# A change to a kernel

A Trainium2 kernel in Tile for eight cores. Each change is traced through the code before it is run; then its result is given, and at the end why.

## The inputs

From the reference program:

~~~python
D_MODEL = 1024
BATCH = 1
SEQ = 256
DEPTH = 2
HEAD_DIM = 64
ROPE_THETA = 10000.0
RMS_EPS = 1e-6
A_HEADS = 8
A_KV = 1
A_WINDOW = 128
A_QBLOCK = 128
B_HEADS = 8
B_KV = 2
CMP_LEN = 32
CMP_STRIDE = 16
CMP_HIDDEN = 256
SLC_LEN = 64
SLC_TOPN = 8
WIN_LEN = 512
B_QBLOCK = 128
FORCE_BONUS = 1e4
C_HEADS = 16
MOBA_BLOCK = 256
MOBA_TOPK = 3
C_QBLOCK = 32
A_QW = A_HEADS * HEAD_DIM
A_KVW = A_KV * HEAD_DIM
B_QW = B_HEADS * HEAD_DIM
B_KVW = B_KV * HEAD_DIM
B_GATEW = 3 * B_HEADS
C_W = C_HEADS * HEAD_DIM
EVEN_SIZES = (A_QW, A_KVW, A_KVW, A_QW, B_QW, B_KVW, B_KVW, B_KVW, B_KVW, B_KVW, B_KVW, B_GATEW, B_QW)
EVEN_WIDTH = A_QW + 2 * A_KVW + A_QW + B_QW + 6 * B_KVW + B_GATEW + B_QW
EVEN_OUT = A_QW + B_QW
ODD_SIZES = (C_W, C_W, C_W, C_W)
ODD_WIDTH = 4 * C_W
N_EVEN = (DEPTH + 1) // 2
N_ODD = DEPTH // 2
kernel_name = "hybrid_swa_nsa_moba_adaln_trunk"
_drawn_inputs = setup_float32
def setup_float32(seed: int = 0) -> dict:
    key = jax.random.key(0)
    ks = jax.random.split(key, 20)
    nrm = lambda k, shape, sc: jax.random.normal(k, shape, jnp.float32) * sc
    d = D_MODEL
    fl = CMP_LEN * HEAD_DIM
    return {
        "x": nrm(ks[0], (BATCH, SEQ, d), 1.0),
        "c": nrm(ks[1], (BATCH, d), 1.0),
        "w_ada": nrm(ks[2], (DEPTH, d, 3 * d), 0.5 * d ** -0.5),
        "b_ada": nrm(ks[3], (DEPTH, 3 * d), 0.01),
        "norm_g": 1.0 + nrm(ks[4], (DEPTH, d), 0.02),
        "w_in_even": nrm(ks[5], (N_EVEN, d, EVEN_WIDTH), d ** -0.5),
        "a_sinks": nrm(ks[6], (N_EVEN, A_HEADS), 0.5),
        "cmp_pe_k": nrm(ks[7], (N_EVEN, CMP_LEN, HEAD_DIM), 0.1),
        "cmp_w1_k": nrm(ks[8], (N_EVEN, fl, CMP_HIDDEN), fl ** -0.5),
        "cmp_w2_k": nrm(ks[9], (N_EVEN, CMP_HIDDEN, HEAD_DIM), CMP_HIDDEN ** -0.5),
        "cmp_pe_v": nrm(ks[10], (N_EVEN, CMP_LEN, HEAD_DIM), 0.1),
        "cmp_w1_v": nrm(ks[11], (N_EVEN, fl, CMP_HIDDEN), fl ** -0.5),
        "cmp_w2_v": nrm(ks[12], (N_EVEN, CMP_HIDDEN, HEAD_DIM), CMP_HIDDEN ** -0.5),
        "w_out_even": nrm(ks[13], (N_EVEN, EVEN_OUT, d), EVEN_OUT ** -0.5),
        "w_in_odd": nrm(ks[14], (N_ODD, d, ODD_WIDTH), d ** -0.5),
        "w_out_odd": nrm(ks[15], (N_ODD, C_W, d), C_W ** -0.5),
        "final_g": 1.0 + nrm(ks[16], (d,), 0.02),
    }
def setup_float32(seed=0):
    import zlib
    import numpy as np
    out = dict(_drawn_inputs(seed))
    spreads = {}
    factors = {'b_ada': 8.0,
     'norm_g': 8.0,
     'a_sinks': 8.0,
     'cmp_pe_k': 8.0,
     'cmp_w1_k': 4.694,
     'cmp_w2_k': 4.795,
     'cmp_pe_v': 8.0,
     'final_g': 2.865}
    for name, (base, spread) in spreads.items():
        noise = np.random.default_rng([zlib.crc32(name.encode()), seed]).standard_normal(out[name].shape)
        drawn = base * np.exp(spread * noise) if base else spread * noise
        out[name] = __import__('jax').numpy.asarray(drawn.astype(out[name].dtype))
    for name, factor in factors.items():
        out[name] = (out[name] * factor).astype(out[name].dtype)
    return out
def setup_inputs():
    return {k: jnp.asarray(v).astype(jnp.bfloat16) for k, v in setup_float32(0).items()}
~~~

## The kernel

This version passes the check below. Parts that the changes do not touch are left out, as marked.

~~~python
import numpy as np
import ml_dtypes
from concourse import mybir
import concourse.bass as bass
DT = mybir.dt
F32, F16, BF = DT.float32, DT.float16, DT.bfloat16
ALU = mybir.AluOpType
ACTF = mybir.ActivationFunctionType
AX = mybir.AxisListType
GROUPS = [list(range(8))]
NEG = -1e30
EPS = 1e-6
NULL = -1e20
def _run(chains):
    heap = [(t, n, g) for n, (t, g) in enumerate(chains)]
    while heap:
        heap.sort(key=lambda e: (e[0], e[1]))
        t, n, g = heap.pop(0)
        try:
            heap.append((t + next(g), n, g))
        except StopIteration:
            pass
# ... lines 23 to 54 left out
def kernel(tc, ins, outs):
# ... lines 56 to 63 left out
    pidv = nc.vector.partition_id()
    pidt = nc.tensor.partition_id()
    with tc.sbuf_pool(name="sb", bufs=1) as sb, \
# ... lines 67 to 71 left out
        def S(shape, dt, name):
            return sb.tile(shape, dt, name=name)
        def bank(pool, dt, name):
            n = 512 if dt == F32 else 1024
            tag = {id(pp): "pp", id(pt): "pt", id(pq): "pq"}[id(pool)]
            return pool.tile([128, n], dt, name=name, tag=tag)
        V, A, P, T = nc.vector, nc.scalar, nc.gpsimd, nc.tensor
# ... lines 79 to 82 left out
        pida = nc.scalar.partition_id()
# ... lines 84 to 86 left out
        def heat(n):
            for _ in range(n):
                T.matmul(warm[:], wsrc[:, 0:128], wsrc[:], start=True, stop=True)
        SYNC = mybir.DependencyInfo(mybir.DependencyClass.Sync, mybir.DependencyReason.SCHED_ONLY)
        gate = {}
        def gated(key, eng, fn):
            gate.setdefault(key, []).append((eng, fn))
        def release(key, after=None):
            trig = after
            for eng, fn in gate.pop(key, []):
                o, i_ = fn()
                d = eng.dma_start(out=o, in_=i_)
                tc.add_manual_dep(d.ins, (trig or cc.last_trigger).ins.name, SYNC, reason="loads behind the exchange")
        sy = nc.sync
        idb = S([128, 128], BF, "idb")
# ... lines 102 to 108 left out
        sy.dma_start(out=c_sb[:], in_=ins["c"][0, :].rearrange("(p k) -> p k", k=8))
        o, i_ = adasrc(0, 0)
        nc.scalar.dma_start(out=o, in_=i_)
        sy.dma_start(out=idb[:], in_=itab[:, :])
        sy.dma_start(out=rw[0:16, :], in_=ins["norm_g"].rearrange("l (k p) -> (l k) p", p=128))
        sy.dma_start(out=rw[16:22, :], in_=ins["b_ada"].rearrange("l (j p) -> (l j) p", p=128))
# ... lines 115 to 117 left out
        sy.dma_start(out=x_sb[:, 1, :], in_=ins["x"][0, 128:256, :])
        A.activation(tanh0[:], wsrc[:, bass.ds(pida, 1)], ACTF.Tanh)
        w0 = S([128, 8, 387], BF, "w0")
# ... lines 121 to 127 left out
        for a in ((0, 64, kof), (64, 64, vof)):
            o, i_ = w0src(*a)
            sy.dma_start(out=o, in_=i_)
        rp = S([128, 256], F32, "rp")
        sy.dma_start(out=rp[:], in_=rtb[:, :])
        for a in ((128, 64, pid * 64), (192, 64, pid * 64 + 1152)):
            gated("E0", sy, lambda a=a: w0src(*a))
        w1c = S([128, 2, 16, 64], BF, "w1c")
        w2c = S([128, 64], BF, "w2c")
        for i, n in enumerate("kv"):
            gated("E0", P, lambda i=i, n=n: (rw[22 + 16 * i:38 + 16 * i, :],
                                            ins["cmp_pe_" + n][0, :, :].flatten().rearrange("(m p) -> m p", p=128)))
            gated("E0", sy, lambda i=i, n=n: (w1c[:, i, :, :], ins["cmp_w1_" + n][0, :, :].rearrange("(m p) h -> p m h", p=128)))
        bt = S([128, bnp.shape[1]], BF, "bt")
        for i, n in enumerate("kv"):
            gated("E0", sy, lambda i=i, n=n: (w2c[64 * i:64 * i + 64, :], ins["cmp_w2_" + n][0, :, :]))
        snk = S([128, 1], BF, "snk")
        gated("E0", sy, lambda: (snk[:], ins["a_sinks"][0, :].partition_broadcast(128)))
        ft = S([128, fnp.shape[1]], F32, "ft")
        gated("E0", sy, lambda: (bt[:], btab[:, :]))
        for a in ((256, 64, pid * 64 + 2456), (320, 64, pid * 64 + 640), (384, 3, pid * 3 + 2432)):
            gated("E0", sy, lambda a=a: w0src(*a))
        for h in range(2):
            gated("EK", sy, lambda h=h: adasrc(1, h))
        gated("EK", sy, lambda: (ft[:], ftab[:, :]))
        wo0 = S([128, 8, 128], BF, "wo0")
        weo = ins["w_out_even"]
        w1 = S([128, 8, 4, 128], BF, "w1")
        def w1src(j):
            return (w1[:, :, j, :], ins["w_in_odd"][0, :, bass.ds(pid * 128 + 1024 * j, 128)].rearrange("(k p) c -> p k c", p=128))
        for j in range(2):
            gated("EK", sy, lambda j=j: w1src(j))
# ... lines 160 to 166 stand in the diff
        gated("E2", sy, lambda: (fg[:], ins["final_g"][:].partition_broadcast(128)))
        rope = rp[:].rearrange("p (t r d) -> p t r d", t=2, r=2)
        idf = ft[:, 0:128]
        mprev, mdiag, mdiag2 = bt[:, 0:128], bt[:, 128:256], bt[:, 128:384]
        mcmp = bt[:, 384:416]
        def rtab(t, i, u, a=0, b=64):
            return rope[:, t, i, a:b].unsqueeze(1).broadcast_to([128, u, b - a])
        idh = S([128, 128], F16, "idh")
        P.tensor_copy(idh[:], idb[:])
        onesb = S([128, 1], BF, "onesb")
        P.memset(onesb[:], 1.0)
        onesf = S([128, 128], F32, "onesf")
        P.memset(onesf[:], 1.0)
        def rsqrt(y, parts, n):
            m = wk.tile([128, 1], F32, name="rq_m" + n)
            d = wk.tile([128, 8], F32, name="rq_d" + n)
            u = wk.tile([128, 1], F32, name="rq_u" + n)
            w = wk.tile([128, 1], F32, name="rq_w" + n)
            V.tensor_scalar(d[:], parts, 0.25, 256.0 * EPS, ALU.mult, ALU.add, accum_out=m[:])
            yield 200
            V.tensor_scalar(u[:].bitcast(DT.int32), m[:].bitcast(DT.int32), -0.5, 0x5F3759DF, ALU.mult, ALU.add)
# ... lines 188 to 190 left out
            V.scalar_tensor_tensor(u[:], w[:], -3.0, u[:], ALU.add, ALU.mult)
# ... lines 192 to 194 left out
            V.scalar_tensor_tensor(y, w[:], -12.0, u[:], ALU.add, ALU.mult)
# ... lines 196 to 199 left out
        f0s = S([128, 3], F32, "f0s")
        f0 = S([128, 8, 3], F32, "f0")
# ... lines 202 to 207 left out
        e2s = [S([128, 128], F16, f"e2s{i}") for i in range(2)]
        e2 = [S([128, 8, 128], F16, f"e2{i}") for i in range(2)]
        ess = [S([128, 1], F32, f"ess{i}") for i in range(2)]
        es = [S([128, 8, 1], F32, f"es{i}") for i in range(2)]
        e3s = [S([128, 128], F16, f"e3s{i}") for i in range(2)]
        e3 = [S([128, 8, 128], F16, f"e3{i}") for i in range(2)]
        e4s = [S([128, 128], F16, f"e4s{i}") for i in range(2)]
        e4 = [S([128, 8, 128], F16, f"e4{i}") for i in range(2)]
        ets = [S([128, 1], F32, f"ets{i}") for i in range(2)]
        et = [S([128, 8, 1], F32, f"et{i}") for i in range(2)]
        P.memset(ecs[:], 0.0)
        P.memset(ecs[0:16, 80:82], 0.25)
        for i in range(2):
            P.memset(eks[i][:, 192:194], 1.0)
        g4 = S([128, 2, 4], F32, "g4")
# ... lines 223 to 230 stand in the diff
             tc.manual_schedule(engines={E.PE, E.DVE, E.Activation, E.Pool}):
            sems = list(cc.sems)
            def gather(dst, src, pat="R p f -> S p R f"):
                s = sems.pop(0)
                n = cc.remote_dma_broadcast_einops(dst[:], src[:], remote_sem=s, repeat=pat)
                cc.wait_inc(s, n, acquire=[dst[:]])
            ct = S([128, 8], F32, "ct")
            A.activation(ct[:], c_sb[:], ACTF.Tanh, scale=0.5)
            V.tensor_scalar(ct[:], ct[:], 0.5, 0.5, ALU.mult, ALU.add)
# ... lines 240 to 244 left out
            rc = S([128, 22], F32, "rc")
            last = {}
            def ada(l, dst):
                for _ in adamm(l, dst, 8):
                    pass
            def adamm(l, dst, cutk):
                ps = bank(pp if l else pq, F32, f"ada{l}")
                for k in range(8):
                    if k == cutk:
                        yield
                    for j in range(3):
                        last["ada"] = T.matmul(ps[:, 2 * j:2 * j + 2], wada[l][:, k, 128 * j:128 * j + 128], ch[:, k, :],
                                 start=k == 0 and j == 0, stop=k == 7, skip_group_check=True)
                pv = ps[:, 0:6].rearrange("p (j t) -> p j t", t=2)
                tm = S([128, 3], F32, f"adat{l}")
                last["tm"] = V.tensor_tensor(tm[:], pv[:, :, 0], rc[:, 16 + 3 * l:19 + 3 * l], ALU.add)
                V.tensor_tensor(dst[:], pv[:, :, 1], tm[:], ALU.add)
                yield
            xt = S([128, 8, 256], BF, "xt")
# ... lines 264 to 307 left out
            e0f = e0[:].rearrange("p r j -> p (r j)")
            sh0 = S([128, 8], F16, "sh0")
# ... lines 310 to 334 left out
            def proj(p, lo, hi, ks=range(8), each=None):
                n = hi - lo
                for k in ks:
                    for i in range(2):
                        for h in (hh, hl):
                            T.matmul(p[:, n * i:n * i + n], h[:, k, 128 * i:128 * i + 128], w0[:, k, lo:hi],
                                     start=k == 0 and i == 0 and h is hh, stop=k == 7 and h is hl, skip_group_check=True)
            proj(pk, 0, 128)
            A.copy(swb[:, 0:128], swp[:, 0:128])
            proj(pqq, 128, 256, range(6))
            prk = S([128, 2, 128], F32, "prk")
            for i in range(2):
                V.scalar_tensor_tensor(prk[:, i, 0:64], pk[:, 128 * i:128 * i + 64], rs0[:, i:i + 1], swb[:, 0:64], ALU.mult, ALU.add)
            t1 = S([128, 2, 64], F32, "k1")
# ... lines 349 to 352 left out
            V.tensor_tensor(t1[:], prk[:, :, 0:64], rope[:, 0], ALU.mult)
            V.tensor_tensor(t2[:, :, 32:64], prk[:, :, 0:32], rope[:, 1, :, 32:64], ALU.mult)
            V.tensor_tensor(rr[:], t1[:], t2[:], ALU.add)
            V.tensor_copy(skk[:, :, 0:64], rr[:])
            skl = V.tensor_tensor(skk[:, :, 64:128], rr[:], skk[:, :, 0:64], ALU.subtract)
            for i in range(2):
                V.scalar_tensor_tensor(eks[i][:, 128:192], pk[:, 128 * i + 64:128 * i + 128], rs0[:, i:i + 1], swb[:, 64:128], ALU.mult, ALU.add)
            tk = bank(pt, F16, "tk")
            for i in range(2):
                T.transpose(tk[:, 128 * i:128 * i + 128], skk[:, i, :], idh[:])
            ekc = V.tensor_copy(eks[0][:, 0:128], tk[:, 0:128])
            V.tensor_copy(eks[1][:, 0:128], tk[:, 128:256])
            for i in range(2):
                gather(ek[i], eks[i])
            release("EK", ekc)
            proj(pqq, 128, 256, (6, 7))
            swq = bank(pp, F32, "swq")
            for k in range(8):
                T.matmul(swq[:, 0:128], sh0[:, k:k + 1].broadcast_to([128, 128]), w0[:, k, 128:256], start=k == 0, stop=k == 7)
            A.copy(swb[:, 128:256], swq[:, 0:128])
            rps2 = bank(pt, BF, "rps2")
# ... lines 374 to 390 stand in the diff
            tqs = []
            def tqcopy(i):
                A.activation(TQ[:, i].rearrange("p u d -> p (u d)"), tqs[i][:, 0:512], ACTF.Copy, scale=0.125)
            for i in range(2):
                V.scalar_tensor_tensor(prq[:, i].rearrange("p u d -> p (u d)"), pqq[:, 128 * i:128 * i + 128],
                                       rs0[:, i:i + 1], swb[:, 128:256], ALU.mult, ALU.add)
            for i in range(2):
                q1 = wk.tile([128, 2, 64], F32, name="q1")
                q2 = wk.tile([128, 2, 64], F32, name="q2")
                qr = wk.tile([128, 2, 64], F32, name="qr")
                P.tensor_tensor(q1[:], prq[:, i], rtab(0, i, 2), ALU.mult)
                V.tensor_tensor(q2[:, :, 0:32], prq[:, i, :, 32:64], rtab(1, i, 2, 0, 32), ALU.mult)
                V.tensor_tensor(q2[:, :, 32:64], prq[:, i, :, 0:32], rtab(1, i, 2, 32, 64), ALU.mult)
                V.tensor_tensor(qr[:], q1[:], q2[:], ALU.add)
                A.copy(st[:, i, :, 0:64], qr[:])
                A.copy(st[:, i, :, 128:192], qr[:])
                V.tensor_tensor(st[:, i, :, 64:128], qr[:], st[:, i, :, 0:64], ALU.subtract)
                ps = bank(pt, F16, f"tq0{i}")
# ... lines 409 to 415 stand in the diff
            ez = S([128, 2, 131], F32, "ez")
            snkf = S([128, 2], F32, "snkf")
            F = {}
            V.tensor_copy(snkf[:, 0:1], snk[:])
            V.tensor_scalar(snkf[:, 1:2], snk[:], -1.0, None, ALU.mult)
            def zevac():
                A.copy(swb[:, 256:387], swz[:, 0:131])
                for i in range(2):
                    A.activation(prz[:, i, :], pz[:, 131 * i:131 * i + 131], ACTF.Copy, scale=rs0[:, i:i + 1])
                P.tensor_tensor(prz[:], prz[:], swb[:, 256:387].unsqueeze(1).broadcast_to([128, 2, 131]), ALU.add)
            def zgate():
                A.activation(ez[:], prz[:], ACTF.Tanh, scale=0.5)
# ... lines 428 to 439 stand in the diff
            hx = S([128, 15], F32, "hx")
            hg = S([128, 2, 15], F16, "hg")
            nmc = S([128, 2], F32, "nmc")
            pc = S([128, 32], F16, "pc")
            pcT = S([16, 256], F16, "pcT")
            dc = S([128, 2], F32, "dc")
            vps = bank(pt, F16, "vps")
            for i in range(2):
                T.transpose(vps[0:64, 128 * i:128 * i + 128],
                            ek[i][:, bass.ds(sq4 + 1, 1), 128:192].rearrange("p o f -> p (o f)"), idh[:])
# ... lines 450 to 461 stand in the diff
            def scoreS(i):
                nk = 128 * (i + 1)
                st0[i]["S"] = sS = bank(pp, F32, f"sS{i}")
                st0[i]["sv3"] = sv3 = sS[:, 0:2 * nk].rearrange("p (b k) -> p b k", b=2)
                for kb in (range(i, -1, -1)):
                    o = sv3[:, :, 128 * kb:128 * kb + 128]
                    if kb == i:
                        T.matmul(o, idb[:], mdiag2, start=True, stop=False, skip_group_check=True)
                    for t in range(2):
                        T.matmul(o, TQ[:, i, 2 + t, :], ek[kb][:, bass.ds(sq4 + 2, 2), 0:128],
                                 start=False, stop=t == 1, skip_group_check=True)
                st0[i]["nm"] = wk.tile([128, 3], F32, name="nm")
                st0[i]["pr"] = wk.tile([128, 3, 256], F16, name="pr")
                st0[i]["esk"] = wk.tile([128, 1], F32, name="esk")
            def scoreA(i):
                st0[i]["A"] = sA = bank(pp, F32, f"sA{i}")
                first = True
                for kb in range(i + 1):
                    o = slice(128 * kb, 128 * kb + 128)
                    T.matmul(sA[:, o], idb[:], mdiag if kb == i else mprev, start=first, stop=False, skip_group_check=True)
                    first = False
                    for t in range(2):
                        T.matmul(sA[:, o], TQ[:, i, t, :], ek[kb][:, 0, 0:128], start=False, stop=t == 1, skip_group_check=True)
            def redS(i):
                V.tensor_reduce(st0[i]["nm"][:, 0:2], st0[i]["sv3"], AX.X, ALU.max, negate=True)
            def redA(i):
                nm = st0[i]["nm"]
                V.tensor_reduce(nm[:, 2:3], st0[i]["A"][:, 0:128 * (i + 1)], AX.X, ALU.max, negate=True)
                V.tensor_scalar(nm[:, 2:3], nm[:, 2:3], snkf[:, 1:2], None, ALU.min)
            def expS(i):
                for b in range(2):
                    A.activation(st0[i]["pr"][:, b, 0:128 * (i + 1)], st0[i]["sv3"][:, b, :], ACTF.Exp, bias=st0[i]["nm"][:, b:b + 1])
            def expA(i):
                nm = st0[i]["nm"]
                A.activation(st0[i]["pr"][:, 2, 0:128 * (i + 1)], st0[i]["A"][:, 0:128 * (i + 1)], ACTF.Exp, bias=nm[:, 2:3])
                A.activation(st0[i]["esk"][:], nm[:, 2:3], ACTF.Exp, bias=snkf[:, 0:1])
            def ptr(i, bs):
                if "tp" not in st0[i]:
                    st0[i]["tp"] = bank(pt, F16, f"tp{i}")
                    st0[i]["pT"] = wk.tile([128, 6, 128], F16, name="pT")
                for b in bs:
                    for kb in range(i + 1):
                        n = b * (i + 1) + kb
                        T.transpose(st0[i]["tp"][:, 128 * n:128 * n + 128], st0[i]["pr"][:, b, 128 * kb:128 * kb + 128], idh[:])
            def pcopy(i, e, lo, hi):
                nk = 128 * (i + 1)
                e(st0[i]["pT"][:, lo * (i + 1):hi * (i + 1), :].rearrange("p k q -> p (k q)"), st0[i]["tp"][:, nk * lo:nk * hi])
            def pvmm(i):
                st0[i]["pv"] = pv = bank(pp, F32, f"pv{i}")
                for b in range(3):
                    for kb in range(i + 1):
                        v = ek[kb][:, 0, 128:193] if b == 2 else \
                            ek[kb][:, bass.ds(sq4 + 2 + b, 1), 128:193].rearrange("p o f -> p (o f)")
                        T.matmul(pv[:, 65 * b:65 * b + 65], st0[i]["pT"][:, b * (i + 1) + kb, :], v,
                                 start=b == 0 and kb == 0, stop=kb == i, skip_group_check=True)
            def norm(i):
                pvv = st0[i]["pv"][:, 0:195].rearrange("p (b d) -> p b d", b=3)
                den = wk.tile([128, 3], F32, name="den")
                V.tensor_copy(den[:, 0:2], pvv[:, 0:2, 64])
                V.tensor_tensor(den[:, 2:3], pvv[:, 2, 64:65], st0[i]["esk"][:], ALU.add)
                V.reciprocal(den[:], den[:])
                V.tensor_tensor(den[:], den[:], g4[:, i, 1:4], ALU.mult)
                st0[i]["o3"] = o3 = wk.tile([128, 3, 64], F32, name="o3")
                V.tensor_tensor(o3[:], pvv[:, :, 0:64], den[:].unsqueeze(2).broadcast_to([128, 3, 64]), ALU.mult)
                V.tensor_tensor(o3[:, 1, :], o3[:, 0, :], o3[:, 1, :], ALU.add)
            def fin(i):
                o3 = st0[i]["o3"]
                V.scalar_tensor_tensor(o3[:, 1, :], pcv[:, i, 0:64], dc[:, i:i + 1], o3[:, 1, :], ALU.mult, ALU.add)
                ob = wk.tile([128, 128], F16, name="ob")
                V.tensor_tensor(ob[:].rearrange("p (b d) -> p b d", b=2), o3[:, 1:3, :], sz[:, i], ALU.mult)
                op = bank(pt, F16, f"op{i}")
# ... lines 533 to 549 stand in the diff
            T.matmul(kp[0:15, 64:128], hg[64:128, 0, :], w2c[64:128, :], start=True, stop=True, skip_group_check=True)
            V.tensor_copy(ecs[0:64, 0:15], kp[0:64, 0:15])
            V.tensor_copy(ecs[0:15, 16:80], kp[0:15, 64:128])
# ... lines 553 to 576 stand in the diff
                for t in range(2):
                    for r in range(4):
                        T.matmul(sC[:, 16 * i:16 * i + 16], TQ[:, i, 2 + t, :],
# ... lines 580 to 594 stand in the diff
                    T.matmul(pvc[:, 65 * i:65 * i + 65], pcT[:, 128 * i:128 * i + 128],
# ... lines 596 to 713 stand in the diff
                    yield 100
                s = bank(pp, F32, f"s1{i}")
# ... lines 716 to 744 stand in the diff
                pv = bank(pp, F32, f"pw{i}")
                for h in range(2):
                    for kb in range(i + 1):
                        T.matmul(pv[:, 65 * h:65 * h + 65], pT[:, h * (i + 1) + kb, :], va1[:, kb, h, :],
                                 start=h == 0 and kb == 0, stop=kb == i, skip_group_check=True)
                yield 350
                pvv = pv[:, 0:130].rearrange("p (b d) -> p b d", b=2)
                den = wk.tile([128, 2], F32, name="den1")
                V.reciprocal(den[:], pvv[:, :, 64])
                yield 200
                o2 = wk.tile([128, 128], F16, name="o2")
                for h in range(2):
                    V.scalar_tensor_tensor(o2[:, 64 * h:64 * h + 64], pvv[:, h, 0:64], den[:, h:h + 1],
                                           sz1[:, 64 * h:64 * h + 64], ALU.mult, ALU.mult)
                yield 350
                op = bank(pt, F16, f"oq{i}")
                T.transpose(op[:, 0:128], o2[:], idh[:])
                yield 250
# ... lines 763 to 768 stand in the diff
                A.copy(x1r[:, i, :], xps[:, 0:128])
                yield 1200
                yq = bank(pp, F32, f"y1{i}")
                for r in range(8):
                    T.matmul(yq[:, 0:128], e3[i][:, r, :], wog[:, r, :], start=r == 0, stop=r == 7)
                yield 700
                V.tensor_tensor(x2[:, i, :], yq[:, 0:128], x1r[:, i, :], ALU.add)
                V.tensor_tensor(e4s[i][:], x2[:, i, :], fg[:], ALU.mult)
                s2 = wk.tile([128, 128], F32, name="s2")
                A.activation(s2[:], x2[:, i, :], ACTF.Square, accum_out=ets[i][:])
                gather(et[i], ets[i])
                gather(e4[i], e4s[i])
                yield 1500
# ... lines 782 to 787 stand in the diff
~~~

## The check

Each version is built for the chip and then run in the instruction-level simulator with its race detector on. The run must end, and the outputs must be finite and agree with the reference within bounds. A version can fail by a data race, a semaphore race, a deadlock, NaN or inf, wrong values, a read of memory that it has not written, or a refusal by the build. The simulator fills memory that was never written with NaN and refuses most reads of bytes that still belong to an earlier tile. Tile gives a tile its slot at its first write; tiles of one tag take their slots in the order in which the code first writes them, while other ready work may be reordered; a deadlock over slots is found when the kernel is built. The race detector takes semaphore waits and drains, with what follows from them, as order. Queue order serves between TensorE's matmuls and transposes, except in the row-tile case below; on another engine it does not order a compute instruction's write after an earlier compute instruction's read, whatever the distance. It also counts as data races, when nothing orders them, two engines on one PSUM bank and 32-partition quadrant, reads included; two matmuls from different row tiles of one tiling mode into one bank and quadrant; and two Pool instructions in which different Q7 cores both read or both write the same 16 partitions, the cores being counted from each operand's start partition. A wait on an engine's compute instruction covers its earlier compute instructions. Most reads of SBUF or PSUM bytes last written under another tensor's name are refused, padding included.

## Change 1, to the kernel above

~~~diff
--- before.py
+++ after.py
@@ -160,7 +160,7 @@
         gated("EC", sy, lambda: (wo0[0:64, :, :], weo[0, 512:1024, :].rearrange("(r p) c -> p r c", p=64)))
         gated("EC", sy, lambda: (wo0[64:128, :, :], weo[0, 0:512, :].rearrange("(r p) c -> p r c", p=64)))
         gated("EC", sy, lambda: w1src(2))
-        gated("E1", sy, lambda: w1src(3))
+        gated("EC", sy, lambda: w1src(3))
         wo1 = S([128, 8, 128], BF, "wo1")
         gated("E2", sy, lambda: (wo1[:], ins["w_out_odd"][0, :, :].rearrange("(r p) c -> p r c", p=128)))
         fg = S([128, 128], BF, "fg")
@@ -223,8 +223,6 @@
         P.memset(g4[:], 1.0)
         va1 = S([128, 2, 2, 65], F16, "va1")
         P.memset(va1[:, :, :, 64:65], 1.0)
-        qp = S([128, 2, 2, 128], F16, "qp")
-        P.memset(qp[:], 0.0)
         E = mybir.EngineType
         bufs = [e0, f0, ec] + ek + e1 + e2 + es + e3 + e4 + et
         with tc.collective(replica_groups=GROUPS, sems=len(bufs), shared_outs=[b[:] for b in bufs]) as cc, \
@@ -374,17 +372,14 @@
             T.transpose(rps2[:, 0:54], rw[:], idb[0:54, 0:54])
             peT = S([128, 32], BF, "peT")
             A.copy(peT[:], rps2[:, 22:54])
-            pz = bank(pp, F32, "pz")
-            proj(pz, 256, 387)
-            swz = bank(pp, F32, "swz")
-            for k in range(8):
-                T.matmul(swz[:, 0:131], sh0[:, k:k + 1].broadcast_to([128, 128]), w0[:, k, 256:387], start=k == 0, stop=k == 7)
             hp = bank(pq, F32, "hp")
             for n in range(2):
                 for m in range(16):
                     T.matmul(hp[64 * n:64 * n + 64, 0:15], w1c[:, n, m, :],
                              peT[:, 16 * n + m:16 * n + m + 1].broadcast_to([128, 15]),
                              start=m == 0, stop=False, skip_group_check=True)
+            pz = bank(pp, F32, "pz")
+            proj(pz, 256, 387, range(3))
             st = S([128, 2, 2, 192], F16, "st")
             TQ = S([128, 2, 4, 128], F16, "TQ")
             prq = S([128, 2, 2, 64], F32, "prq")
@@ -409,7 +404,7 @@
                 for n, (u, o) in enumerate([(0, 0), (0, 64), (1, 0), (1, 64)]):
                     T.transpose(ps[:, 128 * n:128 * n + 128], st[:, i, u, o:o + 128], idh[:])
                 tqs.append(ps)
-                if i == 0:
+                if i:
                     tqcopy(0)
             sz = S([128, 2, 2, 64], F32, "sz")
             prz = S([128, 2, 131], F32, "prz")
@@ -428,12 +423,13 @@
                 P.tensor_scalar(ez[:], ez[:], 0.5, 0.5, ALU.mult, ALU.add)
                 P.tensor_copy(g4[:, :, 0:3], ez[:, :, 128:131])
                 P.tensor_tensor(sz[:].rearrange("p i b d -> p i (b d)"), prz[:, :, 0:128], ez[:, :, 0:128], ALU.mult)
+            P.tensor_scalar(w1[:, :, 0, :], w1[:, :, 0, :], 0.125, None, ALU.mult)
             own = S([128, 5], F32, "own")
             gate0, gate1, G1 = own[:, 0:1], own[:, 1:2], own[:, 4:5]
             xot = S([128, 256], F32, "xot")
             shb = S([128, 512], F16, "shb")
             wog = S([128, 8, 128], F16, "wog")
-            cT = S([128, 2, 128], F16, "cT")
+            cTs = [S([128, 128], F16, f"cT{n}") for n in range(2)]
             sv = pidv // 4 * 4
             sq4 = pidt // 4 * 4
             hu = S([128, 15], F32, "hu")
@@ -450,12 +446,12 @@
             for i in range(2):
                 for e in range(2):
                     src = ek[i][0:64, bass.ds(sv + 1, 1), 0:128].rearrange("p o (s e) -> p (o s) e", e=2)[:, :, e]
-                    V.tensor_copy(cT[64 * e:64 * e + 64, 0, 64 * i:64 * i + 64], src)
+                    V.tensor_copy(cTs[0][64 * e:64 * e + 64, 64 * i:64 * i + 64], src)
             for e in range(2):
-                A.copy(cT[64 * e:64 * e + 64, 1, :], vps[0:64, 0:256].rearrange("p (s e) -> p s e", e=2)[:, :, e])
+                A.copy(cTs[1][64 * e:64 * e + 64, :], vps[0:64, 0:256].rearrange("p (s e) -> p s e", e=2)[:, :, e])
             for n in range(2):
                 for m in range(16):
-                    T.matmul(hp[64 * n:64 * n + 64, 0:15], w1c[:, n, m, :], cT[:, n, m:m + 113:8],
+                    T.matmul(hp[64 * n:64 * n + 64, 0:15], w1c[:, n, m, :], cTs[n][:, m:m + 113:8],
                              start=False, stop=m == 15, skip_group_check=True)
             tqcopy(1)
             st0 = [{}, {}]
@@ -533,17 +529,18 @@
                 T.transpose(op[:, 0:128], ob[:], idh[:])
                 A.copy(e1s[i][:], op[:, 0:128])
                 gather(e1[i], e1s[i])
-            scoreA(0)
-            zevac()
+            swz = bank(pp, F32, "swz")
+            for k in range(8):
+                T.matmul(swz[:, 0:131], sh0[:, k:k + 1].broadcast_to([128, 128]), w0[:, k, 256:387], start=k == 0, stop=k == 7)
+            proj(pz, 256, 387, range(3, 8))
             A.activation(hu[:], hp[:, 0:15], ACTF.Square)
             V.scalar_tensor_tensor(hu[:], hu[:], 1.0 / 0.044715, hp[:, 0:15], ALU.add, ALU.mult)
-            scoreS(0)
             A.activation(hu[:], hu[:], ACTF.Tanh, scale=0.7978845608028654 * 0.044715)
-            redA(0)
             V.scalar_tensor_tensor(hx[:], hu[:], 1.0, hp[:, 0:15], ALU.add, ALU.mult)
-            zgate()
             V.tensor_scalar(hg[:, 0, :], hx[:], 0.5, None, ALU.mult)
             V.scalar_tensor_tensor(hg[:, 1, :], hx[:], 0.5, hg[:, 0, :], ALU.mult, ALU.subtract)
+            zevac()
+            zgate()
             kp = bank(pq, F32, "kp")
             for t in range(2):
                 T.matmul(kp[0:64, 0:15], w2c[0:64, :], hg[0:64, t, :], start=t == 0, stop=t == 1, skip_group_check=True)
@@ -553,24 +550,19 @@
             ecl = V.tensor_tensor(ecs[64:128, 0:15], kp[0:64, 0:15], ecs[0:64, 0:15], ALU.subtract)
             gather(ec, ecs)
             release("EC", ecl)
+            scoreS(0)
+            scoreA(0)
             redS(0)
+            redA(0)
+            expS(0)
+            expA(0)
             scoreS(1)
             scoreA(1)
-            expA(0)
+            ptr(0, (0, 1, 2))
             redS(1)
-            expS(0)
-            ptr(0, (2, 0, 1))
-            ada1 = adamm(1, f0s, 4)
-            next(ada1)
+            pcopy(0, A.copy, 0, 1)
+            pcopy(0, V.tensor_copy, 1, 3)
             redA(1)
-            pcopy(0, V.tensor_copy, 2, 3)
-            pcopy(0, A.copy, 0, 2)
-            pvmm(0)
-            expS(1)
-            expA(1)
-            norm(0)
-            next(ada1)
-            gather(f0, f0s)
             sC = bank(pq, F32, "sC")
             T.matmul(sC[:, 0:32], idb[:], mcmp, start=True, stop=False, skip_group_check=True)
             for i in range(2):
@@ -580,15 +572,19 @@
                                  ec[:, bass.ds(sq4 + r, 1), 0:16].rearrange("p o f -> p (o f)"),
                                  start=False, stop=t == 1 and r == 3, skip_group_check=True)
             V.tensor_reduce(nmc[:], sC[:, 0:32].rearrange("p (i c) -> p i c", i=2), AX.X, ALU.max, negate=True)
+            pvmm(0)
+            expS(1)
             for i in range(2):
                 A.activation(pc[:, 16 * i:16 * i + 16], sC[:, 16 * i:16 * i + 16], ACTF.Exp, bias=nmc[:, i:i + 1])
-            ptr(1, (0, 1, 2))
-            pcopy(1, V.tensor_copy, 1, 3)
-            pcopy(1, A.copy, 0, 1)
+            expA(1)
+            norm(0)
+            ada1 = adamm(1, f0s, 4)
+            next(ada1)
             tpc = bank(pt, F16, "tpc")
             for i in range(2):
                 T.transpose(tpc[0:16, 128 * i:128 * i + 128], pc[:, 16 * i:16 * i + 16], idh[:])
             V.tensor_copy(pcT[:], tpc[0:16, 0:256])
+            ptr(1, (0, 1, 2))
             pvc = bank(pq, F32, "pvc")
             for i in range(2):
                 for r in range(4):
@@ -596,118 +592,111 @@
                              ec[0:16, bass.ds(sq4 + r, 1), 16:81].rearrange("p o f -> p (o f)"),
                              start=i == 0 and r == 0, stop=r == 3, skip_group_check=True)
             pcv = pvc[:, 0:130].rearrange("p (i d) -> p i d", i=2)
-            pvmm(1)
+            pcopy(1, A.copy, 0, 3)
             V.reciprocal(dc[:], pcv[:, :, 64])
             V.tensor_tensor(dc[:], dc[:], g4[:, :, 0], ALU.mult)
+            pvmm(1)
             fin(0)
+            next(ada1)
+            gather(f0, f0s)
             norm(1)
             fin(1)
-            release("E1")
-            def side():
-                f0f = f0[:].rearrange("p r j -> p (r j)")
-                sh1 = S([128, 8], F16, "sh1")
-                V.tensor_copy(sh1[:], f0f[:, 0:8])
-                V.tensor_copy(own[:, 1:2], f0f[:, bass.ds(pidv + 16, 1)])
-                V.tensor_copy(own[:, 2:3], f0f[:, bass.ds(pidv + 8, 1)])
-                V.tensor_copy(own[:, 0:1], e0f[:, bass.ds(pidv + 16, 1)])
-                V.tensor_copy(own[:, 3:4], rc[:, bass.ds(pidv + 8, 1)])
-                yield 500
-                V.scalar_tensor_tensor(G1, own[:, 2:3], 1.0, own[:, 3:4], ALU.add, ALU.mult)
-                A.copy(xot[:], xt[:, bass.ds(pida, 1), :].rearrange("p o f -> p (o f)"))
-                dg = S([128, 128], F32, "dg")
-                V.tensor_scalar(dg[:], idf, gate1, None, ALU.mult)
-                F["f"] = 1
-                yield 1
-                gps = bank(pp, F32, "gps")
-                T.matmul(gps[:, 0:128], onesf[:], dg[:], start=True, stop=True)
-                yield 700
-                gr = S([128, 128], F32, "gr")
-                A.copy(gr[:], gps[:, 0:128])
-                shp = bank(pp, F32, "shp")
-                for j in range(4):
-                    while j == 3 and "x11" not in F:
-                        yield 100
+            x1 = S([128, 2, 128], F32, "x1")
+            x1r = S([128, 2, 128], F32, "x1r")
+            rs1 = S([128, 2], F32, "rs1")
+            x2 = S([128, 2, 128], F32, "x2")
+            qkT = [S([128, 256], F16, f"qkT{i}") for i in range(2)]
+            F = {}
+            A.copy(xot[:], xt[:, bass.ds(pida, 1), :].rearrange("p o f -> p (o f)"))
+            V.tensor_copy(own[:, 0:1], e0f[:, bass.ds(pidv + 16, 1)])
+            V.tensor_copy(own[:, 3:4], rc[:, bass.ds(pidv + 8, 1)])
+            f0f = f0[:].rearrange("p r j -> p (r j)")
+            sh1 = S([128, 8], F16, "sh1")
+            V.tensor_copy(sh1[:], f0f[:, 0:8])
+            V.tensor_copy(own[:, 2:3], f0f[:, bass.ds(pidv + 8, 1)])
+            V.scalar_tensor_tensor(G1, own[:, 2:3], 1.0, own[:, 3:4], ALU.add, ALU.mult)
+            V.tensor_copy(own[:, 1:2], f0f[:, bass.ds(pidv + 16, 1)])
+            dg = S([128, 128], F32, "dg")
+            V.tensor_scalar(dg[:], idf, gate1, None, ALU.mult)
+            gr = S([128, 128], F32, "gr")
+            shp = bank(pp, F32, "shp")
+            def shpart(js):
+                for j in js:
                     for k in range(8):
                         T.matmul(shp[:, 128 * j:128 * j + 128], sh1[:, k:k + 1].broadcast_to([128, 128]), w1[:, k, j, :],
                                  start=k == 0, stop=k == 7)
-                    yield 600
-                A.copy(shb[:], shp[:])
-                F["shb"] = 1
-                while "es1" not in F:
-                    yield 100
-                for r in range(8):
-                    P.tensor_tensor(wog[:, r, :], wo1[:, r, :], gr[:], ALU.mult)
-            def post0(i):
-                while "f" not in F:
-                    yield 100
+            def outp0(i):
                 yp = bank(pp, F32, f"yp{i}")
                 for r in range(8):
                     T.matmul(yp[:, 0:128], wo0[:, r, :], e1[i][:, r, :], start=r == 0, stop=r == 7)
-                yield 700
                 V.scalar_tensor_tensor(x1[:, i, :], yp[:, 0:128], gate0, xot[:, 128 * i:128 * i + 128], ALU.mult, ALU.add)
-                V.tensor_scalar(e2s[i][:], x1[:, i, :], G1, None, ALU.mult)
+                e2op = V.tensor_scalar(e2s[i][:], x1[:, i, :], G1, None, ALU.mult)
                 sqb = wk.tile([128, 128], BF, name="sqb")
                 A.activation(sqb[:], x1[:, i, :], ACTF.Square)
                 gather(e2[i], e2s[i])
-                F["x1%d" % i] = 1
-                if i:
-                    release("E2")
-                yield 450
                 ssp = bank(pq, F32, f"ssp{i}")
                 T.matmul(ssp[:, 0:1], sqb[:], onesb[:], start=True, stop=True)
-                yield 250
-                V.tensor_copy(ess[i][:], ssp[:, 0:1])
-                yield 200
+                A.copy(ess[i][:], ssp[:, 0:1])
                 gather(es[i], ess[i])
-                F["es%d" % i] = 1
-                yield 1000
-                yield from layer1(i)
-            x1 = S([128, 2, 128], F32, "x1")
-            kT = [S([128, 128], F16, f"kT{i}") for i in range(2)]
-            x1r = S([128, 2, 128], F32, "x1r")
-            rs1 = S([128, 2], F32, "rs1")
-            x2 = S([128, 2, 128], F32, "x2")
-            def layer1(i):
-                nk = 128 * (i + 1)
+                return e2op
+            shpart((0, 1))
+            outp0(0)
+            e2op = outp0(1)
+            release("E2", e2op)
+            gps = bank(pp, F32, "gps")
+            T.matmul(gps[:, 0:128], onesf[:], dg[:], start=True, stop=True)
+            A.copy(gr[:], gps[:, 0:128])
+            shpart((2, 3))
+            A.copy(shb[:], shp[:])
+            heat(2)
+            pjs = []
+            ms = {}
+            def rs(i):
+                ms[i] = yield from rsqrt(rs1[:, i:i + 1], es[i][:].rearrange("p r o -> p (r o)"), "y")
+            def inproj(i):
                 pj = bank(pp, F32, f"pj{i}")
                 for k in range(8):
                     T.matmul(pj[:], e2[i][:, k, :], w1[:, k].rearrange("p j c -> p (j c)"), start=k == 0, stop=False, skip_group_check=True)
-                m = yield from rsqrt(rs1[:, i:i + 1], es[i][:].rearrange("p r o -> p (r o)"), "y")
+                sd = wk.tile([128, 1], F32, name="sd")
+                P.tensor_scalar(sd[:], ms[i], rs1[:, i:i + 1], 1.0 / 256, ALU.mult, ALU.mult)
+                dgs = wk.tile([128, 128], F16, name="dgs")
+                P.tensor_scalar(dgs[:], idh[:], sd[:], None, ALU.mult)
+                T.matmul(pj[:, 256:512], dgs[:], shb[:, 256:512], start=False, stop=True, skip_group_check=True)
+                pjs.append(pj)
+            _run([(0, rs(0)), (700, rs(1))])
+            inproj(0)
+            inproj(1)
+            def layer1(i):
+                nk = 128 * (i + 1)
+                pj = pjs[i]
                 sc = rs1[:, i:i + 1]
-                while "shb" not in F:
-                    yield 100
-                sd = wk.tile([128, 1], F32, name="sd")
-                V.scalar_tensor_tensor(sd[:], m, 1.0 / 256, sc, ALU.mult, ALU.mult)
-                yield 200
-                dgs = wk.tile([128, 128], F16, name="dgs")
-                V.tensor_scalar(dgs[:], idh[:], sd[:], None, ALU.mult)
-                yield 200
-                T.matmul(pj[:], dgs[:], shb[:], start=False, stop=True, skip_group_check=True)
-                yield 450
-                pu = pj[:, 0:256].rearrange("p (u d) -> p u d", u=4)
                 t1 = wk.tile([128, 4, 64], F32, name="u1")
                 t2 = wk.tile([128, 4, 64], F32, name="u2")
                 qe = wk.tile([128, 4, 64], F32, name="qe")
-                A.activation(qe[:], pu, ACTF.Copy, scale=sc)
-                yield 350
-                P.tensor_tensor(t1[:], qe[:], rtab(0, i, 4), ALU.mult)
+                V.scalar_tensor_tensor(qe[:].rearrange("p u d -> p (u d)"), pj[:, 0:256], sc, shb[:, 0:256], ALU.mult, ALU.add)
+                P.tensor_tensor(t1[:, 0:2], qe[:, 0:2], rtab(0, i, 2), ALU.mult)
+                yield 330
+                V.tensor_tensor(t1[:, 2:4], qe[:, 2:4], rtab(0, i, 2), ALU.mult)
                 V.tensor_tensor(t2[:, :, 0:32], qe[:, :, 32:64], rtab(1, i, 4, 0, 32), ALU.mult)
                 V.tensor_tensor(t2[:, :, 32:64], qe[:, :, 0:32], rtab(1, i, 4, 32, 64), ALU.mult)
                 p1 = wk.tile([128, 128], F32, name="p1")
                 A.activation(va1[:, i, :, 0:64], pj[:, 256:384].rearrange("p (h d) -> p h d", h=2), ACTF.Copy, scale=sc)
+                A.activation(p1[:], pj[:, 384:512], ACTF.Copy, scale=sc)
                 F["v%d" % i] = 1
-                yield 800
+                ez = wk.tile([128, 128], F32, name="ez1")
+                sz1 = wk.tile([128, 128], F32, name="sz1")
+                A.activation(ez[:], p1[:], ACTF.Tanh, scale=0.5)
+                P.tensor_scalar(ez[:], ez[:], 0.5, 0.5, ALU.mult, ALU.add)
+                P.tensor_tensor(sz1[:], p1[:], ez[:], ALU.mult)
+                yield 700
                 qk = wk.tile([128, 256], F16, name="qk")
                 V.tensor_tensor(qk[:].rearrange("p (u d) -> p u d", u=4), t1[:], t2[:], ALU.add)
-                A.activation(p1[:], pj[:, 384:512], ACTF.Copy, scale=sc)
                 yield 400
                 qps = bank(pt, F16, f"qt{i}")
                 for h in (1, 0):
                     T.transpose(qps[:, 128 * h:128 * h + 128], qk[:, 128 * h:128 * h + 128], idh[:])
-                yield 250
-                A.activation(qp[0:64, 0, i, :], qps[0:64, 0:128], ACTF.Copy, scale=0.125)
-                V.tensor_scalar(qp[64:128, 1, i, :], qps[64:128, 0:128], 0.125, None, ALU.mult)
-                V.tensor_copy(kT[i][:], qps[:, 128:256])
+                yield 200
+                V.tensor_copy(qkT[i][:], qps[:, 0:256])
                 F["k%d" % i] = 1
                 yield 300
                 while i and "k0" not in F:
@@ -716,29 +705,23 @@
                 s3 = s[:, 0:2 * nk].rearrange("p (h k) -> p h k", h=2)
                 T.matmul(s3[:, :, nk - 128:nk], idb[:], mdiag2, start=True, stop=False, skip_group_check=True)
                 for h in range(2):
+                    p = slice(64 * h, 64 * h + 64)
                     for kb in range(i + 1):
-                        T.matmul(s3[:, h, 128 * kb:128 * kb + 128], qp[:, h, i, :], kT[kb][:], start=False, stop=True, skip_group_check=True)
+                        T.matmul(s3[:, h, 128 * kb:128 * kb + 128], qkT[i][p, 0:128], qkT[kb][p, 128:256],
+                                 start=False, stop=True, skip_group_check=True)
                 yield 400
                 nm = wk.tile([128, 2], F32, name="nm1")
                 V.tensor_reduce(nm[:], s3, AX.X, ALU.max, negate=True)
                 yield 400 + 250 * i
                 pr = wk.tile([128, 2, 256], F16, name="pr1")
-                tp = bank(pt, F16, f"tq{i}")
                 pT = wk.tile([128, 4, 128], F16, name="pT1")
                 for h in range(2):
                     A.activation(pr[:, h, 0:nk], s3[:, h, :], ACTF.Exp, bias=nm[:, h:h + 1])
-                    yield 300
+                    yield 250
+                    tp = bank(pt, F16, f"tq{i}{h}")
                     for kb in range(i + 1):
-                        n = h * (i + 1) + kb
-                        T.transpose(tp[:, 128 * n:128 * n + 128], pr[:, h, 128 * kb:128 * kb + 128], idh[:])
-                yield 250
-                ez = wk.tile([128, 128], F32, name="ez1")
-                A.activation(ez[:], p1[:], ACTF.Tanh, scale=0.5)
-                sz1 = wk.tile([128, 128], F32, name="sz1")
-                P.tensor_scalar(ez[:], ez[:], 0.5, 0.5, ALU.mult, ALU.add)
-                P.tensor_tensor(sz1[:], p1[:], ez[:], ALU.mult)
-                V.tensor_copy(pT[:, 0:i + 1, :].rearrange("p k q -> p (k q)"), tp[:, 0:nk])
-                A.copy(pT[:, i + 1:2 * (i + 1), :].rearrange("p k q -> p (k q)"), tp[:, nk:2 * nk])
+                        T.transpose(tp[:, 128 * kb:128 * kb + 128], pr[:, h, 128 * kb:128 * kb + 128], idh[:])
+                    (A.copy if h else V.tensor_copy)(pT[:, h * (i + 1):(h + 1) * (i + 1), :].rearrange("p k q -> p (k q)"), tp[:, 0:nk])
                 yield 300 + 150 * i
                 while i and "v0" not in F:
                     yield 100
@@ -763,6 +746,9 @@
                 A.copy(e3s[i][:], op[:, 0:128])
                 yield 250
                 gather(e3[i], e3s[i])
+                if i == 0:
+                    for r in range(8):
+                        P.tensor_tensor(wog[:, r, :], wo1[:, r, :], gr[:], ALU.mult)
                 xps = bank(pq, F32, f"x1rp{i}")
                 T.transpose(xps[:, 0:128], x1[:, i, :], idf)
                 yield 250
@@ -782,6 +768,7 @@
                 rf = wk.tile([128, 1], F32, name="rf")
                 yield from rsqrt(rf[:], et[i][:].rearrange("p r o -> p (r o)"), "z")
                 fo = S([128, 8, 128], BF, f"fo{i}")
-                V.tensor_scalar(fo[:], e4[i][:], rf[:], None, ALU.mult)
+                V.tensor_scalar(fo[:, 0:5, :], e4[i][:, 0:5, :], rf[:], None, ALU.mult)
+                A.activation(fo[:, 5:8, :], e4[i][:, 5:8, :], ACTF.Copy, scale=rf[:])
                 sy.dma_start(out=out[0, 128 * i:128 * i + 128, :], in_=fo[:].rearrange("p r c -> p (r c)"))
-            _run([(0, side()), (1500, post0(0)), (2300, post0(1))])
+            _run([(0, layer1(0)), (1700, layer1(1))])
~~~

### Trace

1. Hunks in order, without judgement.
- w1src(3) moves from key "E1" to "EC".
- qp, a zeroed [128,2,2,128] F16 tile, is removed.
- pz (tag pp) starts with k 0..2 after hp's first half. swz moves later.
- tqcopy(0) runs at i=1.
- Pool scales w1[:, :, 0, :] by 0.125. cT splits into two tiles.
- swz and pz k 3..7 move after `fin`'s definition. zevac and zgate follow hg.
- scoreS, scoreA, exps, ptr, pcopy, sC, pvmm, norm and ada1 are reordered. The f0 gather moves after fin(0).
- side/post0 become straight code: shpart, outp0, gps, heat(2), rs and inproj.
- layer1 uses qkT[i] [128,256] F16, and its score matmuls take 64-partition slices into s. Each head gets its own tp bank. wog is written after the i=0 e3 gather.
- The final scale is split between VectorE and ScalarE.

2. w1 loads. Is every column block loaded before use? Blocks 0 and 1 are gated under "EK", 2 and 3 under "EC", and `release("EC", ecl)` still stands. With `release("E1")` removed, no entry keyed "E1" remains in the printed lines. shpart((2, 3)) and inproj read the same tile w1, so tracked dependencies cover the DMA. The gate holds.

3. Scaling. `P.tensor_scalar(w1[:, :, 0, :], ..., 0.125, ...)` has SBUF operands only, which is legal for Pool, and follows `release("EK", ekc)`, where the load is emitted. It multiplies q's weights by a power of two. Both e2·w1 and shb's first 128 columns carry 0.125, and rope is linear, so q carries it once. The old code applied 0.125 on the copy into qp, and the new `V.tensor_copy(qkT[i][:], qps[:, 0:256])` applies none. The numbers agree.

4. pz in two parts. `start=k == 0 and i == 0 and h is hh` fires once, at k=0. The second call begins at k=3 with start False, and stop fires at k=7. Between them tq and the second half of hp go to other banks. The range n·i is 0..130, then 131..261, within 512. zevac is emitted after both swz and pz end. No bits of pz are cleared in between.

5. cTs. Tile 0 is written by VectorE for e=0,1 and i=0,1, so partitions 0..127 and columns 0..127. Tile 1 is written by ScalarE for both halves. `cTs[n][:, m:m + 113:8]` gives 15 columns, the last at m+112 ≤ 127. Every byte is written under its name before the read.

6. Compressed branch and f0. hu, hx, hg follow hp in the old order. The new `gather(f0, f0s)` comes after fin(0), and its readers (`sh1`, own[:, 1:3]) come later. `sems.pop(0)` runs alike on all cores, so semaphore numbers match. No wait precedes its own send in the trace.

7. Shift part of layer 1. inproj adds dgs·shb only for columns 256:512, with dgs = m·rs/256. Columns 0:256 get `pj*sc + shb`. After the later scale by sc, the v and z columns get shb too, because m·sc²/256 is one. Both halves therefore carry the shift once. pj[:, 256:512] has stop=True; the bank's bits were set at k=0..7 and are still set, so the add happens. Closed.

8. PSUM banks under pp. shp stays open over yp0, yp1 and gps, which makes four with shp. The pool's bufs are in left-out lines, so the slot total cannot be formed. pj0 and pj1 come after shp is read. Nothing printed shows a cycle.

9. Scores of layer 1. The question is what the removed padding in qp did. Before, `qp[:, h, i, :]` and `kT[kb][:]` both spanned 128 partitions, with zeros in the other head's half, so every score matmul used the full array rows. Now
`p = slice(64 * h, 64 * h + 64)` and `T.matmul(s3[:, h, 128 * kb:128 * kb + 128], qkT[i][p, 0:128], qkT[kb][p, 128:256], ...)`.
Trip i=0, h=0, kb=0: K = partitions 0..63, M=128, output partitions 0..127, bytes 0..511 of bank s10. Trip i=0, h=1, kb=0: K = partitions 64..127, M=128, output partitions 0..127, bytes 512..1023 of the same bank. For i=1: h=0 writes bytes 0..511 and 512..1023, h=1 writes 1024..1535 and 1536..2047, again one 2 KiB bank, all four quadrants.

10. Is that pair two row tiles of one mode? Both have 64 contraction rows and 128 output columns. The row comes from the operands' start partition, 0 against 64, so the mode is the same (64 rows by 128 columns) and the row tiles differ. The Trainium skill's PSUM page says that two TensorE writes from different row tiles of one tiling mode into one bank and quadrant collide, with error 1004 or wrong sums. Disjoint columns do not help, since a collision is by bank and quadrant.

11. Does anything order h=0 before h=1? Between them the loop emits no other instruction and no wait. Tile gives two TensorE instructions queue order only, and that does not serve across row tiles. The only wait h=1 could carry is on qkT[i] from VectorE, or qkT[0], both already needed by h=0, so it says nothing about h=0's completion. `s` is one tile, so the bank cannot differ. The identity matmul for the mask is full-row, but it precedes both and does not separate them.

12. A contrast in the passing code: kp takes `w2c[0:64, :]` into kp[0:64, 0:15] (M=64) and `hg[64:128, 0, :]` into kp[0:15, 64:128] (M=15, a 32-column tile). Those have different column sizes and so different tiling modes. The layer-1 pair has M=128 on both sides, so this difference is absent there.

13. Remaining places. `V.scalar_tensor_tensor(qe, pj, sc, shb, ...)` has one PSUM input, and shb is in SBUF. `P.tensor_scalar(sd[:], ms[i], ...)` reads SBUF. tq{i}{h} is filled to at most 256 F16 columns, and pT slots h(i+1)..(h+1)(i+1) are all written. fo's blocks 0..4 and 5..7 cover all eight. wog is written in the i=0 chain after gr and before yq. These hold.

14. Weighing: the arithmetic is kept, and the slot question has no printed evidence against it. The 64-row score matmuls at partitions 0 and 64 into one bank, with nothing between, occur on every core and every schedule. The forecast is that the race detector reports a PSUM data race between the h=0 and h=1 score matmuls, first in s10.

Verdict before the run: it fails with a data race (chance of passing: 4 in 100).

### Result

The version failed with a data race.

~~~text
concourse.bass_interp.WorkerRaceCondition: Worker process crashed during simulation: 1 (exit code 1), 3 (exit code 1), 4 (exit code 1), 5 (exit code 1), 7 (exit code 1), 8 (exit code 1)
Worker 1 raised bass_rust.PsumBankConflict: PSUM bank conflict (core 0): PE WRITE(s10_1018) and the earlier PE WRITE(s10_1018) both use PSUM bank 1, partitions 0-31, and nothing orders them: the earlier instruction is PE instruction #869 and engine PE is only synchronized with PE instructions through #865. PSUM collision: two Tensor Engine matmuls from different row tiles (stationary operands at SBUF partitions 0 and 64, tiling mode 64x128) write the same PSUM bank quadrant (partitions 0-127 and 0-127) without ordering. The PE array runs different row tiles of one tiling mode concurrently; on  [cut]
Prior Instruction I-1020 :  PE Matmult out=[dt.float32@s10_1018_set:[[512, 128], [1, 128]]] in=[dt.float16@qkT0_849_set+128:[[256, 64], [1, 128]], dt.float16@qkT0_849_set:[[256, 64], [1, 128]]] start_tensor_calc=False stop_tensor_calc=True tile_size=(64, 128) tile_position=(0, 0) ldweights=False  layer=timed_kernel
Current Instruction I-1021 :  PE Matmult out=[dt.float32@s10_1018_set+128:[[512, 128], [1, 128]]] in=[dt.float16@qkT0_849_set+16512:[[256, 64], [1, 128]], dt.float16@qkT0_849_set+16384:[[256, 64], [1, 128]]] start_tensor_calc=False stop_tensor_calc=True tile_size=(64, 128) tile_position=(64, 0) ldweights=False  update:S[PE_88]+=3 layer=timed_kernel
Prior Instruction Traceback:
File "kernel.py", line 774, in kernel
_run([(0, layer1(0)), (1700, layer1(1))])
File "kernel.py", line 20, in _run
heap.append((t + next(g), n, g))
File "kernel.py", line 710, in layer1
T.matmul(s3[:, h, 128 * kb:128 * kb + 128], qkT[i][p, 0:128], qkT[kb][p, 128:256],
Curre
~~~

## Why change 1 failed

Another version passed the same check. Against the failing version:

~~~diff
--- before.py
+++ after.py
@@ -701,27 +701,30 @@
                 yield 300
                 while i and "k0" not in F:
                     yield 100
-                s = bank(pp, F32, f"s1{i}")
-                s3 = s[:, 0:2 * nk].rearrange("p (h k) -> p h k", h=2)
-                T.matmul(s3[:, :, nk - 128:nk], idb[:], mdiag2, start=True, stop=False, skip_group_check=True)
+                nm = wk.tile([128, 2], F32, name="nm1")
+                pr = wk.tile([128, 2, 256], F16, name="pr1")
+                pT = wk.tile([128, 4, 128], F16, name="pT1")
+                ss = []
                 for h in range(2):
                     p = slice(64 * h, 64 * h + 64)
+                    s = bank(pp, F32, f"s1{i}{h}")
+                    T.matmul(s[:, nk - 128:nk], idb[:], mdiag, start=True, stop=False, skip_group_check=True)
                     for kb in range(i + 1):
-                        T.matmul(s3[:, h, 128 * kb:128 * kb + 128], qkT[i][p, 0:128], qkT[kb][p, 128:256],
+                        T.matmul(s[:, 128 * kb:128 * kb + 128], qkT[i][p, 0:128], qkT[kb][p, 128:256],
                                  start=False, stop=True, skip_group_check=True)
-                yield 400
-                nm = wk.tile([128, 2], F32, name="nm1")
-                V.tensor_reduce(nm[:], s3, AX.X, ALU.max, negate=True)
-                yield 400 + 250 * i
-                pr = wk.tile([128, 2, 256], F16, name="pr1")
-                pT = wk.tile([128, 4, 128], F16, name="pT1")
+                    ss.append(s)
+                yield 300
                 for h in range(2):
-                    A.activation(pr[:, h, 0:nk], s3[:, h, :], ACTF.Exp, bias=nm[:, h:h + 1])
-                    yield 250
+                    V.tensor_reduce(nm[:, h:h + 1], ss[h][:, 0:nk], AX.X, ALU.max, negate=True)
+                    yield 250 + 150 * i
+                    A.activation(pr[:, h, 0:nk], ss[h][:, 0:nk], ACTF.Exp, bias=nm[:, h:h + 1])
+                yield 250
+                for h in range(2):
                     tp = bank(pt, F16, f"tq{i}{h}")
                     for kb in range(i + 1):
                         T.transpose(tp[:, 128 * kb:128 * kb + 128], pr[:, h, 128 * kb:128 * kb + 128], idh[:])
                     (A.copy if h else V.tensor_copy)(pT[:, h * (i + 1):(h + 1) * (i + 1), :].rearrange("p k q -> p (k q)"), tp[:, 0:nk])
+                    yield 200
                 yield 300 + 150 * i
                 while i and "v0" not in F:
                     yield 100
~~~

Change 1 drops the zero-padded `qp`. Its 128-partition operands gave both heads' score matmuls the full array rows. The new operands are `qkT[i][p, 0:128]` and `qkT[kb][p, 128:256]` with `p = slice(64 * h, 64 * h + 64)`. For i=0 the h=0 matmul is I-1020, at tile_position (0, 0). The h=1 matmul is I-1021, at (64, 0). Both have tile_size (64, 128) and write partitions 0-127 of the one bank of `s10`, at columns 0..127 and 128..255.

Nothing is emitted between them. PE is synchronized only through #865, and the earlier write is #869. The rule stands in the message, in the check's text and in the Trainium skill's PSUM page: queue order does not cover two row tiles of one tiling mode in one bank and quadrant. Disjoint columns do not help.

The repair allocates `s = bank(pp, F32, f"s1{i}{h}")` inside the head loop, with its own `mdiag` mask matmul, and both reduce and exp read `ss[h]`. Two live tiles never share a bank, so this cures the collision; it does not merely quiet the check.

A chip would be harmed too. The PSUM page measured error 1004 for such pairs at 4 or more fp32 columns per matmul, and here there are 128 (this kernel not run on a chip).

The trace in hindsight. The forecast was right, and by the real cause. Steps 9 to 11 decided it: K is 64 at partitions 0 and 64, M is 128, there is one bank `s10`, and nothing lies between. The message prints the same tiles and offsets.

Step 8 left the pp slot total open because the pool's bufs are in left-out lines. This run got past the build, and the passing version holds up to two score banks per i. Step 12 inferred a different column tile for the `kp` pair from M=64 against M=15. Both versions keep those lines, and one passes, which agrees with it in the simulator only. The arithmetic of steps 3 and 7 stays in the passing version, so its pass supports them there.

To carry over. When a change replaces zero-padded full-height matmul operands by 64-partition slices, list for each pair of matmuls the start partition, tile size and output bank. Two row tiles of one tiling mode need different banks or quadrants, or a wait or an explicit drain between them, even at disjoint columns.
